# Deferring the last row's sum of squares from the end of the first mixer into the start of the second mixer's input stage

A Trainium2 kernel in raw Bass, reviewed for correctness before it was run.

## The reference

~~~python
import jax, jax.numpy as jnp
from jax import lax
import numpy as np
D_MODEL = 1024
BATCH = 1
SEQ = 512
DEPTH = 2
DEC_BATCH = 1
DEC_SEQ = 512
PAST_LEN = 128
N_MIXERS = 2
RMS_EPS = 1e-6
NEG_BIG = -1e30
A_GROUPS = ((128, 1), (512, 4), (2048, 16))
A_HEADS = 8
A_HEAD_DIM = 128
A_GROUP_WIDTH = A_HEADS * A_HEAD_DIM
A_BRANCH = A_GROUP_WIDTH
A_IN = len(A_GROUPS) * 3 * A_GROUP_WIDTH + A_BRANCH
ALIBI_MAX_EXP = 8.0
B_HEADS = 16
B_NOPE = 64
B_ROPE = 32
B_V = 64
B_Q_LORA = 384
B_KV_LORA = 256
B_BRANCH = B_HEADS * B_V
B_IN = B_Q_LORA + B_KV_LORA + B_ROPE + B_BRANCH
ROPE_THETA = 10000.0
Q_BLOCK = 128
kernel_name = "hybrid_dilated_mla_encoder"
def rms_norm(x, g):
    xf = x.astype(jnp.float32)
    y = xf * lax.rsqrt(jnp.mean(xf * xf, axis=-1, keepdims=True) + RMS_EPS)
    return (y * g.astype(jnp.float32)).astype(x.dtype)
def alibi_slopes(n):
    return (2.0 ** (-ALIBI_MAX_EXP * np.arange(1, n + 1) / n)).astype(np.float32)
def dilated_window_attention(q, k, v, slopes, window, dilation):
    B, S, H, dh = q.shape
    radius = (window // 2) // dilation
    blk = radius
    L = S // dilation
    nb = -(-L // blk)
    Lp = nb * blk
    def to_sub(t, pad_lo, pad_hi):
        t = t.reshape(B, L, dilation, H, dh).transpose(0, 2, 3, 1, 4)
        t = jnp.pad(t, ((0, 0), (0, 0), (0, 0), (pad_lo, pad_hi), (0, 0)))
        return t.reshape(B, dilation, H, -1, blk, dh)
    qb = to_sub(q, 0, Lp - L)
    kb = to_sub(k, blk, Lp - L + blk)
    vb = to_sub(v, blk, Lp - L + blk)
    scale = dh ** -0.5
    s = jnp.concatenate(
        [jnp.einsum('brhnqd,brhnkd->brhnqk', qb, kb[:, :, :, c:c + nb]) for c in range(3)],
        axis=-1).astype(jnp.float32) * scale
    i = np.arange(blk)[:, None]
    j = np.arange(3 * blk)[None, :]
    delta = j - blk - i
    u_q = np.arange(nb)[:, None, None] * blk + i[None]
    u_k = u_q + delta[None]
    valid = (np.abs(delta) <= radius)[None] & (u_k >= 0) & (u_k < L)
    bias = (-slopes[:, None, None] * (np.abs(delta) * dilation)[None]).astype(np.float32)
    s = s + jnp.asarray(bias)[:, None]
    s = jnp.where(jnp.asarray(valid), s, NEG_BIG)
    lse = jax.nn.logsumexp(s, axis=-1)
    p = jnp.exp(s - lse[..., None]).astype(v.dtype)
    o = sum(jnp.einsum('brhnqk,brhnkd->brhnqd', p[..., c * blk:(c + 1) * blk],
                       vb[:, :, :, c:c + nb]) for c in range(3))
    def from_sub(t):
        t = t.reshape(B, dilation, H, Lp, -1)[:, :, :, :L]
        return t.transpose(0, 3, 1, 2, 4).reshape(B, S, H, -1)
    return from_sub(o), from_sub(lse[..., None])[..., 0]
def dilated_mixer(h, w_in, w_out):
    B, S, _ = h.shape
    proj = h @ w_in
    gw = A_GROUP_WIDTH
    slopes = alibi_slopes(len(A_GROUPS) * A_HEADS).reshape(len(A_GROUPS), A_HEADS)
    outs, lses = [], []
    for g, (window, dil) in enumerate(A_GROUPS):
        base = 3 * gw * g
        q, k, v = (proj[..., base + n * gw: base + (n + 1) * gw].reshape(B, S, A_HEADS, A_HEAD_DIM)
                   for n in range(3))
        o, lse = dilated_window_attention(q, k, v, slopes[g], window, dil)
        outs.append(o)
        lses.append(lse)
    wts = jax.nn.softmax(jnp.stack(lses), axis=0)
    o = jnp.sum(wts[..., None] * jnp.stack(outs).astype(jnp.float32), axis=0)
    gate = proj[..., -A_BRANCH:]
    y = o.reshape(B, S, A_BRANCH).astype(h.dtype) * jax.nn.silu(gate)
    return y @ w_out
def rope_tables(S):
    inv_freq = (ROPE_THETA ** (-np.arange(0, B_ROPE, 2) / B_ROPE)).astype(np.float32)
    ang = jnp.arange(S, dtype=jnp.float32)[:, None] * jnp.asarray(inv_freq)[None, :]
    return jnp.cos(ang), jnp.sin(ang)
def apply_rope(x, cos, sin):
    xf = x.astype(jnp.float32)
    half = xf.shape[-1] // 2
    x1, x2 = xf[..., :half], xf[..., half:]
    c, s = cos[None, :, None, :], sin[None, :, None, :]
    return jnp.concatenate([x1 * c - x2 * s, x1 * s + x2 * c], axis=-1).astype(x.dtype)
def blockwise_attention(q, k, v):
    B, S, H, dq = q.shape
    scale = dq ** -0.5
    qb = q.reshape(B, S // Q_BLOCK, Q_BLOCK, H, dq).transpose(1, 0, 2, 3, 4)
    def one_block(qblk):
        s = jnp.einsum('bqhd,bkhd->bhqk', qblk, k).astype(jnp.float32) * scale
        p = jax.nn.softmax(s, axis=-1).astype(v.dtype)
        return jnp.einsum('bhqk,bkhd->bqhd', p, v)
    o = lax.map(one_block, qb)
    return o.transpose(1, 0, 2, 3, 4).reshape(B, S, H, -1)
def mla_mixer(h, w_in, q_norm_g, w_q_up, kv_norm_g, w_kv_up, w_out):
    B, S, _ = h.shape
    proj = h @ w_in
    c_q, c_kv, k_rope, gate = jnp.split(
        proj, [B_Q_LORA, B_Q_LORA + B_KV_LORA, B_Q_LORA + B_KV_LORA + B_ROPE], axis=-1)
    q = (rms_norm(c_q, q_norm_g) @ w_q_up).reshape(B, S, B_HEADS, B_NOPE + B_ROPE)
    kv = (rms_norm(c_kv, kv_norm_g) @ w_kv_up).reshape(B, S, B_HEADS, B_NOPE + B_V)
    cos, sin = rope_tables(S)
    q_rope = apply_rope(q[..., B_NOPE:], cos, sin)
    k_rope = apply_rope(k_rope[:, :, None, :], cos, sin)
    qf = jnp.concatenate([q[..., :B_NOPE], q_rope], axis=-1)
    kf = jnp.concatenate([kv[..., :B_NOPE], jnp.broadcast_to(k_rope, (B, S, B_HEADS, B_ROPE))], axis=-1)
    o = blockwise_attention(qf, kf, kv[..., B_NOPE:])
    y = o.reshape(B, S, B_BRANCH) * jax.nn.silu(gate)
    return y @ w_out
def encoder_trunk(x, norm_g, a_w_in, a_w_out, b_w_in, b_q_norm_g, b_w_q_up,
                  b_kv_norm_g, b_w_kv_up, b_w_out, final_norm_g):
    for i in range(DEPTH):
        h = rms_norm(x, norm_g[i])
        j = i // N_MIXERS
        if i % N_MIXERS == 0:
            y = dilated_mixer(h, a_w_in[j], a_w_out[j])
        else:
            y = mla_mixer(h, b_w_in[j], b_q_norm_g[j], b_w_q_up[j],
                          b_kv_norm_g[j], b_w_kv_up[j], b_w_out[j])
        x = x + y
    return rms_norm(x, final_norm_g)
def setup_inputs(seed: int = 0) -> dict:
    key = jax.random.key(seed)
    ks = jax.random.split(key, 13)
    n_a = (DEPTH + 1) // 2
    n_b = DEPTH // 2
    f32 = jnp.float32
    def nrm(k, shape, scale):
        return jax.random.normal(k, shape, f32) * scale
    return {
        "x_prompt": nrm(ks[0], (BATCH, SEQ, D_MODEL), 1.0),
        "x_sample": nrm(ks[1], (DEC_BATCH, DEC_SEQ, D_MODEL), 1.0),
        "norm_g": 1.0 + nrm(ks[2], (DEPTH, D_MODEL), 0.01),
        "a_w_in": nrm(ks[3], (n_a, D_MODEL, A_IN), D_MODEL ** -0.5),
        "a_w_out": nrm(ks[4], (n_a, A_BRANCH, D_MODEL), A_BRANCH ** -0.5),
        "b_w_in": nrm(ks[5], (n_b, D_MODEL, B_IN), D_MODEL ** -0.5),
        "b_q_norm_g": 1.0 + nrm(ks[6], (n_b, B_Q_LORA), 0.01),
        "b_w_q_up": nrm(ks[7], (n_b, B_Q_LORA, B_HEADS * (B_NOPE + B_ROPE)), B_Q_LORA ** -0.5),
        "b_kv_norm_g": 1.0 + nrm(ks[8], (n_b, B_KV_LORA), 0.01),
        "b_w_kv_up": nrm(ks[9], (n_b, B_KV_LORA, B_HEADS * (B_NOPE + B_V)), B_KV_LORA ** -0.5),
        "b_w_out": nrm(ks[10], (n_b, B_BRANCH, D_MODEL), B_BRANCH ** -0.5),
        "final_norm_g": 1.0 + nrm(ks[11], (D_MODEL,), 0.01),
    }
def reference(x_prompt, x_sample, norm_g, a_w_in, a_w_out, b_w_in, b_q_norm_g,
              b_w_q_up, b_kv_norm_g, b_w_kv_up, b_w_out, final_norm_g):
    y_prompt = encoder_trunk(x_prompt, norm_g, a_w_in, a_w_out, b_w_in, b_q_norm_g,
                             b_w_q_up, b_kv_norm_g, b_w_kv_up, b_w_out, final_norm_g)
    y_sample = encoder_trunk(x_sample, norm_g, a_w_in, a_w_out, b_w_in, b_q_norm_g,
                             b_w_q_up, b_kv_norm_g, b_w_kv_up, b_w_out, final_norm_g)
    return (y_prompt, y_sample)
_drawn_inputs = setup_inputs
def setup_inputs(seed=0):
    import zlib
    import numpy as np
    out = dict(_drawn_inputs(seed))
    spreads = {}
    factors = {'norm_g': 8.0, 'b_q_norm_g': 8.0, 'b_kv_norm_g': 8.0, 'final_norm_g': 5.65}
    for name, (base, spread) in spreads.items():
        noise = np.random.default_rng([zlib.crc32(name.encode()), seed]).standard_normal(out[name].shape)
        drawn = base * np.exp(spread * noise) if base else spread * noise
        out[name] = __import__('jax').numpy.asarray(drawn.astype(out[name].dtype))
    for name, factor in factors.items():
        out[name] = (out[name] * factor).astype(out[name].dtype)
    return out
~~~

## The kernel before

This version passed the check below.

Parts that the change does not touch are left out, as marked.

~~~python
from contextlib import ExitStack
import concourse.bass as bass
from concourse import mybir
F32 = mybir.dt.float32
F32R = mybir.dt.float32r
ALU = mybir.AluOpType
ACT = mybir.ActivationFunctionType
AX = mybir.AxisListType
P = 128
D = 1024
KT = D // P
S = 512
NB = 2
QT = S // P
NT = NB * QT
HALF = D // 2
RMS_EPS = 1e-6
A_HEADS = 8
A_DIM = 128
A_SCALE = float(A_DIM) ** -0.5
HI, LO = 0, 1
SPLIT_PRODUCT = ((HI, HI), (HI, LO), (LO, HI))
PROJ = ["q0", "k0", "v0", "q1", "k1", "q2", "k2", "v1", "gate", "v2"]
OUT_ROWS = 2 * NT
def is_first(h):
    return isinstance(h, int) and h == 0
def is_past(h):
    return isinstance(h, int) and h == A_HEADS
def block_slot(name):
    return PROJ.index(name) % 2
def proj_no(h, name):
    return h * len(PROJ) + PROJ.index(name)
NORM_TURNS = NB * KT
TURNS = {"v2": 0, "p": 2, "v0": 10, "v1": 12}
TURNS_FIRST = {"v0": 0, "v1": 2}
def turn_no(h, kind, n):
    if is_first(h):
        return NORM_TURNS + TURNS_FIRST[kind] + n
    return h * 14 + NORM_TURNS - 10 + TURNS[kind] + n
SUMS = {"s0": 0, "s1": 4, "s2": 8}
SUMS_OF_HEAD = 12
def sum_no(h, kind, n):
    return h * SUMS_OF_HEAD + SUMS[kind] + n
def sum_slot(kind, n):
    return (SUMS[kind] + n) % 2
ROW_SLOTS = [("k1", 0), ("k1", 1), ("q2", 0), ("q2", 1), ("k2", 0), ("k2", 1), ("v1", 0), ("v1", 1)]
def rows_beside(name, b):
    at = ROW_SLOTS.index((name, b))
    return [(r, r // NT, r % NT) for r in (2 * at, 2 * at + 1)]
def last_row(r):
    return r, r % 2, r // 2
LAST_TURNS = [("v2", 0), ("v2", 1), ("turn", 0, 0), ("turn", 0, 1), ("weigh", 0, 0), ("turn", 0, 2), ("weigh", 0, 1),
              ("turn", 0, 3), ("weigh", 0, 2), ("turn", 1, 0), ("weigh", 0, 3), ("gated", 0), ("turn", 1, 1),
              ("weigh", 1, 0), ("turn", 1, 2), ("row", 0), ("row", 1), ("weigh", 1, 1), ("turn", 1, 3),
              ("row", 2), ("row", 3), ("weigh", 1, 2), ("row", 4), ("weigh", 1, 3), ("gated", 1),
              ("square", 0), ("row", 5), ("row", 6), ("row", 7), ("square", 1), ("square", 2), ("square", 3)]
for i_last in range(NT // 2, NT):
    LAST_TURNS += [("row", 2 * i_last), ("row", 2 * i_last + 1), ("square", i_last)]
    if i_last == NT // 2 + 1:
        LAST_TURNS += [("rate", 0)]
def row_no(h, r):
    return h * OUT_ROWS - OUT_ROWS + r
def turn_slot(h, kind, n):
    return ((TURNS_FIRST if is_first(h) else TURNS)[kind] + n) % 2
def key_chunk(v, c):
    if c in (0, QT):
        return v.rearrange("p (j s w) -> p s j w", j=QT, w=16)[:, 0:8:7]
    return v.rearrange("p (j u) -> p j u", j=QT)[:, :, 32 * c - 16:32 * c + 16]
def block_major(v, ps):
    return v.rearrange("p (t j w) -> p j t w", t=QT, j=QT), ps.rearrange("p (j t w) -> p j t w", t=QT, j=QT)
def chunk_major(v, ps):
    inner = (v[:, P:].rearrange("p (c j w) -> p j c w", c=QT - 1, j=QT),
             ps.rearrange("p (j u) -> p j u", j=QT)[:, :, 16:P - 16].rearrange("p j (c w) -> p j c w", w=32))
    ends = (v[:, 0:P].rearrange("p (s j w) -> p s j w", s=2, j=QT), key_chunk(ps, 0))
    return inner, ends
BETWEEN = {
    ("q0", 0): (("v2", 0), ("v2", 1)),
    ("k0", 0): (("turn", 0, 0), ("turn", 0, 1)),
    ("k0", 1): (("weigh", 0, 0), ("turn", 0, 2), ("weigh", 0, 1), ("turn", 0, 3)),
    ("v0", 0): (("weigh", 0, 2), ("weigh", 0, 3), ("turn", 1, 0), ("turn", 1, 1)),
    ("v0", 1): (("weigh", 1, 0), ("turn", 1, 2), ("weigh", 1, 1), ("turn", 1, 3)),
    ("q1", 0): (("weigh", 1, 2), ("weigh", 1, 3)),
}
GATED = {("v0", 0): 0, ("q1", 0): 1}
DVE_STEPS = 17
CHUNK_QUERIES = {1: ((0, 1), (1, 0)), 2: ((1, 1), (2, 0)), 3: ((2, 1), (3, 0)), 0: ((0, 0), (3, 1))}
def stage_a(nc, io, X, after, ident, minus_half, x_loaded):
    with ExitStack() as ctx:
        def sb(name, shape, dt=F32):
            return ctx.enter_context(nc.sbuf_tensor(name, shape, dt))
        def sem(name):
            return ctx.enter_context(nc.semaphore(name))
# ... lines 93 to 107 left out
        g_col = sb("g_col", [P, KT])
        ss = sb("ss", [P, NT])
        ms = sb("ms", [P, NT])
        rstd = sb("rstd", [P, NT])
        st_blk = sb("st_blk", [P, NB, QT, 2])
        st_tile = sb("st_tile", [P, NB, QT, 2])
# ... lines 114 to 120 left out
        bank = [ctx.enter_context(nc.psum_tensor(f"bankA{i}", [P, S], F32)) for i in range(8)]
# ... lines 122 to 125 left out
        squared = sem("squared")
        mean_ready = sem("mean_ready")
        rstd_ready = sem("rstd_ready")
        x_scaled = sem("x_scaled")
        raw_loaded = [sem(f"raw_loaded{i}") for i in range(2)]
        bias_loaded = sem("bias_loaded")
# ... lines 132 to 202 left out
        def _(pool):
            for b in range(NB):
                cols = slice(b * QT, (b + 1) * QT)
                pool.wait_ge(mean_ready, b + 1)
                pool.tensor_tensor(rstd[:, cols], ms[:, cols], minus_half[:, cols], ALU.pow).then_inc(rstd_ready, 1)
                if b == 0:
                    pool.wait_ge(w_hi, 1)
# ... lines 210 to 219 left out
            with pool.Fori(1, A_HEADS) as h:
                weigh_probs(h)
            pool.wait_ge(mean_ready, NB + 1)
            pool.tensor_tensor(after["rstd"][:, 0:QT], after["ms"][:, 0:QT], minus_half[:, 0:QT],
                               ALU.pow).then_inc(rstd_ready, 1)
            pool.wait_ge(rstd_ready, NB + 1)
        @block.scalar
        def _(act):
            spare = [val[part][:].rearrange("p g b t c -> p g (b t c)") for part in (HI, LO)]
            junk = [scaled_x[:, j, :] for j in range(QT)] + [spare[j // 3][:, j % 3, :] for j in range(QT)]
            def square(i):
                act.wait_ge(x_loaded[i], 16)
                act.activation(junk[i], X[:, i, :], ACT.Square, accum_out=ss[:, i:i + 1]).then_inc(squared, 1)
            def norm_turn(b, k):
                n = b * KT + k
# ... lines 235 to 278 left out
            def exps(h, g, bs):
                for b in bs:
                    act.wait_ge(negmax_ready, h * 3 + 1 + (0 if g == 0 else 1 + b))
                    st = st_blk if g == 0 else st_dil
                    for t in range(QT):
                        ins = act.activation(prob[:, g, b, t, :], prob[:, g, b, t, :], ACT.Exp,
                                             bias=negmax[:, g, b, t:t + 1], scale=A_SCALE,
                                             accum_out=st[:, b, t, 1:2])
                    if not (g == 0 and b == 0):
                        ins.then_inc(exp_done, 1)
# ... lines 289 to 291 left out
            for i in range(QT):
                square(i)
            split_weights(0, "q0")
            square(QT)
            square(QT + 1)
            act.wait_ge(g_loaded, 16)
            for k in range(KT):
                norm_turn(0, k)
                if k in (1, 3):
                    square(QT + 2 + k // 2)
            split_weights(0, "k0")
            for k in range(KT):
# ... lines 304 to 350 left out
            def last_square(i):
# ... lines 352 to 354 left out
                if i >= QT:
                    act.wait_ge(row_squared, i - QT + 1)
                act.activation(scaled_x[:, i % QT, :], X[:, i, :], ACT.Square,
                               accum_out=after["ss"][:, i:i + 1]).then_inc(row_squared, 1)
            for step in LAST_TURNS:
                if step[0] == "gated":
                    take_gated(A_HEADS, step[1])
                elif step[0] == "square":
                    last_square(step[1])
                else:
                    stand_between(A_HEADS, step)
        @block.vector
        def _(dve):
            def rate(b):
                cols = slice(b * QT, (b + 1) * QT)
                dve.wait_ge(squared, (b + 1) * QT)
                dve.tensor_scalar(ms[:, cols], ss[:, cols], 1.0 / D, RMS_EPS, ALU.mult, ALU.add).then_inc(mean_ready, 1)
            def scale(b, c):
                cols = slice(c * HALF, (c + 1) * HALF)
                if b:
                    dve.wait_ge(turned, (c + 1) * KT // 2)
                for j in range(QT):
                    i = b * QT + j
                    ins = dve.tensor_scalar(scaled_x[:, j, cols], X[:, i, cols], rstd[:, i:i + 1], None, ALU.mult)
                ins.then_inc(x_scaled, 1)
            def norm_turn(b, k):
                n = b * KT + k
                cols = slice(b * S, (b + 1) * S)
                dve.wait_ge(turn_hi, n + 1)
                dve.scalar_tensor_tensor(hT[LO][:, k, cols], norm_ps[n % 4][:, :], g_col[:, k:k + 1],
                                         hT[HI][:, k, cols], ALU.mult, ALU.subtract).then_inc(turn_taken, 1)
            rate(0)
            dve.wait_ge(rstd_ready, 1)
            scale(0, 0)
            scale(0, 1)
            dve.wait_ge(g_loaded, 16)
            for k in range(KT):
                norm_turn(0, k)
                if k == 4:
                    rate(1)
            dve.wait_ge(rstd_ready, 2)
            scale(1, 0)
            scale(1, 1)
# ... lines 398 to 571 left out
            head(A_HEADS - 1)
            for step in LAST_TURNS:
                if step[0] == "gated":
                    take_gated(A_HEADS, step[1])
                elif step[0] == "row":
                    add_rows(A_HEADS, [last_row(step[1])], row_ps)
                elif step[0] == "rate":
                    dve.wait_ge(row_squared, QT)
                    dve.tensor_scalar(after["ms"][:, 0:QT], after["ss"][:, 0:QT], 1.0 / D, RMS_EPS, ALU.mult,
                                      ALU.add).then_inc(mean_ready, 1)
                else:
                    stand_between(A_HEADS, step)
        @block.tensor
        def _(pe):
            def norm_turns(b, ks):
                for k in ks:
                    n = b * KT + k
                    if k % (KT // 2) == 0:
                        pe.wait_ge(x_scaled, 2 * b + k // (KT // 2) + 1)
                    if n >= 4:
                        pe.wait_ge(turn_taken, n - 3)
# ... lines 593 to 734 left out
            head(A_HEADS - 1)
            for step in LAST_TURNS:
                if step[0] == "row":
                    output(A_HEADS, [last_row(step[1])], row_ps)
                else:
                    stand_between(A_HEADS, step)
B_HEADS = 16
B_PAIRS = B_HEADS // 2
B_NOPE, B_ROPE, B_V = 64, 32, 64
B_QK = B_NOPE + B_ROPE
B_SCALE = float(B_QK) ** -0.5
CQ, CKV = 384, 256
KQ, KKV = CQ // P, CKV // P
GATES = (3, 4, 5, 6, 0, 1, 2, 7)
def stage_b_in(nc, io, X, after, ident, minus_half, keep):
    cT, kT, gateT = keep["cT"], keep["kT"], keep["gateT"]
    with ExitStack() as ctx:
        def sb(name, shape, dt=F32):
            return ctx.enter_context(nc.sbuf_tensor(name, shape, dt))
        def sem(name):
            return ctx.enter_context(nc.semaphore(name))
        hT = [sb(f"hTb{s}", [P, KT, NB * S], F32R) for s in "hl"]
        w = [sb(f"wb{s}", [P, KT * (CKV + B_ROPE) + KT * P], F32R) for s in "hl"]
        scratch = gateT[:].rearrange("p m t -> p (m t)")
        scaled_x = scratch[:, 0:QT * D].rearrange("p (j d) -> p j d", j=QT)
        early = sb("early", [P, QT * CQ])
        raw = scratch[:, QT * D:QT * D + KT * CQ]
        g_col = sb("gb_col", [P, KT])
        gq_col = sb("gq_col", [P, KQ])
        gkv_col = sb("gkv_col", [P, KKV])
        rope_tab = sb("rope_tab", [P, 2, QT, B_ROPE // 2])
        key_rope = scratch[:, 7 * D:8 * D].rearrange("p (i c) -> p i c", i=NT)
        spare = raw[:, KT * (CKV + B_ROPE):]
        rot = spare[:, 0:4 * QT * B_ROPE // 2].rearrange("p (m j c) -> p m j c", m=4, j=QT)
        kr_raw = spare[:, 4 * QT * B_ROPE // 2:4 * QT * B_ROPE // 2 + NT * B_ROPE].rearrange("p (i c) -> p i c", i=NT)
        ss, ms, rstd = after["ss"], after["ms"], after["rstd"]
        stat = sb("stat", [P, 3, 2, NT])
        bank, ring_done = keep["bank"], keep["ring_done"]
        proj_ps, turn_ps = bank[0:4], bank[4:8]
        small_loaded = sem("b_small_loaded")
        next_loaded = sem("b_next_loaded")
        raw_loaded = sem("b_raw_loaded")
        mean_ready = sem("b_mean_ready")
        rstd_ready = sem("b_rstd_ready")
        x_scaled = sem("b_x_scaled")
        turned = sem("b_turned")
        turn_hi = sem("b_turn_hi")
        turn_taken = sem("b_turn_taken")
        w_hi = sem("b_w_hi")
        w_split = sem("b_w_split")
        lat_done = sem("b_lat_done")
        lat_squared = sem("b_lat_squared")
        lat_mean = sem("b_lat_mean")
        lat_rstd = sem("b_lat_rstd")
        lat_taken = sem("b_lat_taken")
        zeroed = sem("b_zeroed")
        rope_step = sem("b_rope_step")
        rope_done = sem("b_rope_done")
        graw_loaded = [sem(f"b_graw_loaded{i}") for i in range(KT)]
        g_hi = sem("b_g_hi")
        g_split, g_split_next = sem("b_g_split"), sem("b_g_split_next")
        gate_done = sem("b_gate_done")
        gate_exp = sem("b_gate_exp")
        gate_step = sem("b_gate_step")
        gate_taken = sem("b_gate_taken")
        first_hi, first_split = sem("b_first_hi"), sem("b_first_split")
        widths = (CQ, CKV + B_ROPE)
        ktiles = (KQ, KKV)
        TQ, TKV = NORM_TURNS, NORM_TURNS + NB * KQ
        TR = TKV + NB * KKV
        gate_at = (KT * widths[1], 0)
        first_q = slice(KT * P, KT * P + KQ * 2 * P)
        first_kv = slice(KT * P + KQ * 2 * P, KT * P + (KQ + KKV) * 2 * P)
        def gw(part, g, k):
            at = gate_at[g % 2] + k * P
            return w[part][:, at:at + P]
        def gw_all(part, g):
            return w[part][:, gate_at[g % 2]:gate_at[g % 2] + KT * P]
        def latent(c, i):
            wide, j = (CQ, CKV)[c], i % QT
            if i < QT:
                return early[:, j * wide:(j + 1) * wide]
            at = c * QT * CQ + j * wide
            return scratch[:, at:at + wide]
        block = ctx.enter_context(nc.Block())
        @block.sync
        def _(sp):
            sp.dma_start(raw[:, :], io["b_w_cq"]).then_inc(raw_loaded, 16)
            for dst, name in ((g_col, "g1"), (gq_col, "gq"), (gkv_col, "gkv")):
                sp.dma_start(dst[:, :], io[name]).then_inc(small_loaded, 16)
            sp.dma_start(rope_tab[:].rearrange("p a j c -> p (a j c)"), io["rope_tok"]).then_inc(small_loaded, 16)
            def load_gate(n):
                sp.dma_start(gateT[:, n, :], io["b_w_gate"][n]).then_inc(graw_loaded[n], 16)
            sp.wait_ge(w_split, KT)
            sp.dma_start(raw[:, 0:KT * widths[1]], io["b_w_ckv"]).then_inc(raw_loaded, 16)
            sp.wait_ge(turned, NORM_TURNS)
            load_gate(3)
            sp.dma_start(keep["raw_kv"][:, :], io["b_w_kv"][0]).then_inc(next_loaded, 16)
            sp.dma_start(keep["raw_q"][:, :], io["b_w_q"][0]).then_inc(next_loaded, 16)
            sp.wait_ge(w_split, 2 * KT)
            load_gate(4)
            load_gate(5)
            sp.wait_ge(rope_done, NB)
            load_gate(6)
            sp.wait_ge(turned, TR)
            for n in range(3):
                load_gate(n)
            sp.wait_ge(turned, TR + NB)
            load_gate(7)
            sp.wait_ge(next_loaded, 32)
        @block.gpsimd
        def _(pool):
            cols = slice(QT, 2 * QT)
            pool.wait_ge(mean_ready, 1)
            pool.tensor_tensor(rstd[:, cols], ms[:, cols], minus_half[:, cols], ALU.pow).then_inc(rstd_ready, 1)
            pool.memset(key_rope, 0.0).then_inc(zeroed, 1)
            pool.wait_ge(zeroed, 1)
            for k in range(KT):
                cols = slice(k * CQ, (k + 1) * CQ)
                pool.wait_ge(w_hi, k + 1)
                pool.tensor_tensor(w[LO][:, cols], raw[:, cols], w[HI][:, cols], ALU.subtract).then_inc(w_split, 1)
            for n in range(2 * NT):
                c, i = divmod(n, NT)
                pool.wait_ge(lat_mean, n + 1)
                pool.tensor_tensor(stat[:, 2, c, i:i + 1], stat[:, 1, c, i:i + 1], minus_half[:, 0:1],
                                   ALU.pow).then_inc(lat_rstd, 1)
            for g in range(2, KT):
                pool.wait_ge(g_hi, g + 1)
                pool.tensor_tensor(gw_all(LO, g), gateT[:, GATES[g], :], gw_all(HI, g),
                                   ALU.subtract).then_inc(g_split_next, 1)
                if g == 4:
                    for n, (raw_first, cols) in enumerate(((keep["raw_q"], first_q), (keep["raw_kv"], first_kv))):
                        pool.wait_ge(first_hi, n + 1)
                        pool.tensor_tensor(w[LO][:, cols], raw_first[:, :], w[HI][:, cols],
                                           ALU.subtract).then_inc(first_split, 1)
        @block.scalar
        def _(act):
            def split_w(c, k):
                act.wait_ge(raw_loaded, 16 * (c + 1))
                cols = slice(k * widths[c], (k + 1) * widths[c])
                act.activation(w[HI][:, cols], raw[:, cols], ACT.Copy).then_inc(w_hi, 1)
            def turn(n, dst, scale=None):
                act.wait_ge(turned, n + 1)
                if scale is None:
                    act.activation(dst, turn_ps[n % 4][:, :], ACT.Copy).then_inc(turn_hi, 1)
                else:
                    act.activation(dst, turn_ps[n % 4][:, :], ACT.Copy, scale=scale).then_inc(turn_hi, 1)
            def norm_turn(b, k):
                turn(b * KT + k, hT[HI][:, k, b * S:(b + 1) * S], g_col[:, k:k + 1])
            def square(c, i):
                n = c * NT + i
                act.wait_ge(lat_done, n + 1)
                cols = (CQ, CKV)[c]
                act.activation(latent(c, i), proj_ps[n % 4][:, 0:cols], ACT.Square,
                               accum_out=stat[:, 0, c, i:i + 1]).then_inc(lat_squared, 1)
            def latent_turn(c, b, k):
                turn((TQ, TKV)[c] + b * ktiles[c] + k, cT[c][HI][:, k, b * S:(b + 1) * S],
                     (gq_col, gkv_col)[c][:, k:k + 1])
            def split_gate(g):
                act.wait_ge(graw_loaded[GATES[g]], 16)
                if g < 2:
                    act.wait_ge(lat_done, (g + 1) * NT)
                else:
                    act.wait_ge(gate_done, 2 * (g - 1))
                act.activation(gw_all(HI, g), gateT[:, GATES[g], :], ACT.Copy).then_inc(g_hi, 1)
            act.wait_ge(small_loaded, 64)
            for k in range(KT):
                norm_turn(0, k)
                split_w(0, k)
            square(0, 0)
            square(0, 1)
            for k in range(4):
                norm_turn(1, k)
            square(0, 2)
            for k in range(4, KT):
                norm_turn(1, k)
            for i in range(3, NT - 1):
                square(0, i)
            act.wait_ge(lat_done, NT)
            for k in range(KT):
                split_w(1, k)
            square(0, NT - 1)
            for k in range(KQ):
                latent_turn(0, 0, k)
            for i in range(NT):
                square(1, i)
                if i == 2:
                    split_gate(0)
            split_gate(1)
            for c in range(2):
                for b in range(NB):
                    for k in range(ktiles[c]):
                        if c or b:
                            latent_turn(c, b, k)
            for b in range(NB):
                n = TR + b
                act.wait_ge(turned, n + 1)
                for par in range(2):
                    ins = act.activation(kT[HI][B_NOPE:B_QK, par, b, :], turn_ps[n % 4][B_NOPE:B_QK, :], ACT.Copy)
                ins.then_inc(turn_hi, 1)
            for n in range(KT):
                for b in range(NB):
                    act.wait_ge(gate_done, 2 * n + b + 1)
                    act.activation(gateT[:, GATES[n], b * S:(b + 1) * S], proj_ps[(2 * n + b) % 4][:, :], ACT.Exp,
# ... lines 939 to 946 left out
        def _(dve):
            def rate(b):
                cols = slice(b * QT, (b + 1) * QT)
                dve.tensor_scalar(ms[:, cols], ss[:, cols], 1.0 / D, RMS_EPS, ALU.mult, ALU.add).then_inc(mean_ready, 1)
            def scale(b, c):
                cols = slice(c * HALF, (c + 1) * HALF)
                if b:
                    dve.wait_ge(turned, (c + 1) * KT // 2)
                for j in range(QT):
                    i = b * QT + j
                    ins = dve.tensor_scalar(scaled_x[:, j, cols], X[:, i, cols], rstd[:, i:i + 1], None, ALU.mult)
                ins.then_inc(x_scaled, 1)
            def split_w(c, k):
                cols = slice(k * widths[c], (k + 1) * widths[c])
                dve.wait_ge(w_hi, c * KT + k + 1)
                dve.tensor_tensor(w[LO][:, cols], raw[:, cols], w[HI][:, cols], ALU.subtract).then_inc(w_split, 1)
            def turn(n, hi, lo, scale):
                dve.wait_ge(turn_hi, n + 1)
                dve.scalar_tensor_tensor(lo, turn_ps[n % 4][:, :], scale, hi, ALU.mult,
                                         ALU.subtract).then_inc(turn_taken, 1)
            def norm_turn(b, k):
                cols = slice(b * S, (b + 1) * S)
                turn(b * KT + k, hT[HI][:, k, cols], hT[LO][:, k, cols], g_col[:, k:k + 1])
            def normalize(c, i):
                n, cols = c * NT + i, (CQ, CKV)[c]
                dve.wait_ge(lat_squared, n + 1)
                dve.tensor_scalar(stat[:, 1, c, i:i + 1], stat[:, 0, c, i:i + 1], 1.0 / cols, RMS_EPS,
                                  ALU.mult, ALU.add).then_inc(lat_mean, 1)
                if c == 1:
                    dve.tensor_copy(kr_raw[:, i, :], proj_ps[n % 4][:, CKV:CKV + B_ROPE])
                dve.wait_ge(lat_rstd, n + 1)
                dve.tensor_scalar(latent(c, i), proj_ps[n % 4][:, 0:cols], stat[:, 2, c, i:i + 1],
                                  None, ALU.mult).then_inc(lat_taken, 1)
            def latent_turn(c, b, k):
                tok = slice(b * S, (b + 1) * S)
                turn((TQ, TKV)[c] + b * ktiles[c] + k, cT[c][HI][:, k, tok], cT[c][LO][:, k, tok],
                     (gq_col, gkv_col)[c][:, k:k + 1])
            def split_gate(g):
                dve.wait_ge(g_hi, g + 1)
                dve.tensor_tensor(gw_all(LO, g), gateT[:, GATES[g], :], gw_all(HI, g), ALU.subtract).then_inc(g_split, 1)
            rate(1)
            scale(0, 0)
            scale(0, 1)
            dve.wait_ge(small_loaded, 64)
            for k in range(KT):
                norm_turn(0, k)
            dve.wait_ge(rstd_ready, 1)
            scale(1, 0)
            scale(1, 1)
            normalize(0, 0)
            normalize(0, 1)
            for k in range(4):
                norm_turn(1, k)
            normalize(0, 2)
            for k in range(4, KT):
                norm_turn(1, k)
            for i in range(3, NT - 1):
                normalize(0, i)
            dve.wait_ge(w_split, KT)
            for k in range(KT):
                split_w(1, k)
            normalize(0, NT - 1)
            for k in range(KQ):
                latent_turn(0, 0, k)
            for i in range(NT):
                normalize(1, i)
                if i == 2:
                    split_gate(0)
            split_gate(1)
            dve.wait_ge(lat_taken, 2 * NT)
            dve.wait_ge(zeroed, 1)
            half = B_ROPE // 2
            for b in range(NB):
                x1 = kr_raw[:, b * QT:(b + 1) * QT, 0:half]
                x2 = kr_raw[:, b * QT:(b + 1) * QT, half:B_ROPE]
                cos, sin = rope_tab[:, 0], rope_tab[:, 1]
                if b:
                    dve.wait_ge(rope_done, b)
                for m, (x, tab) in enumerate(((x1, cos), (x2, sin), (x1, sin), (x2, cos))):
                    ins = dve.tensor_tensor(rot[:, m], x, tab, ALU.mult)
                ins.then_inc(rope_step, 1)
# ... lines 1028 to 1054 left out
        def _(pe):
# ... lines 1056 to 1061 left out
            def norm_turns(b, c):
                pe.wait_ge(x_scaled, 2 * b + c + 1)
                for k in range(c * KT // 2, (c + 1) * KT // 2):
                    turn(b * KT + k, [scaled_x[:, j, k * P:(k + 1) * P] for j in range(QT)])
# ... lines 1066 to 1137 left out
UNITS = ((0, 0), (0, 1), (1, 0), (1, 1))
ORDER = [
# ... lines 1140 to 1158 left out
LAST_KV = [s for s in ORDER if s[0] in ("k_up", "v_up")][-1]
LAST_Q = [s for s in ORDER if s[0] == "q_up"][-1]
# ... lines 1161 to 1164 left out
FINAL = [
# ... lines 1166 to 1183 left out
    ("turn", 3, 2), ("weigh", 3, 1), ("turn", 3, 3), ("own", 0), ("own", 8), ("weigh", 3, 2), ("weigh", 3, 3),
    ("own", 1), ("fold", 3), ("own", 9), ("own", 2), ("y", 3), ("square", 0), ("own", 10), ("own", 3), ("square", 1),
    ("square", 2), ("own", 11), ("square", 3), ("own", 4), ("own", 12), ("square", 4), ("own", 5), ("rate", 0, 4),
    ("own", 13), ("square", 5), ("own", 6), ("final", 0), ("final", 1), ("own", 14), ("own", 7), ("own", 15),
    ("final", 2), ("square", 6), ("rate", 4, 6), ("final", 3), ("square", 7), ("rate", 6, 8), ("final", 4),
    ("final", 5), ("final", 6), ("final", 7),
]
RATES = [s for s in FINAL if s[0] == "rate"]
RING = 5
EARLY = [("q_up", 0, 0), ("k_up", 0), ("q_up", 0, 1), ("k_up", 1), ("v_up", 0)]
USERS = ("k_up", "q_up", "v_up", "score", "out", "own")
TURNERS = ("turn", "v_turn")
# ... lines 1196 to 1212 left out
def stage_b_heads(nc, io, X, ident, minus_half, keep):
    cT, kT, gateT = keep["cT"], keep["kT"], keep["gateT"]
    with ExitStack() as ctx:
        def sb(name, shape, dt=F32):
            return ctx.enter_context(nc.sbuf_tensor(name, shape, dt))
        def sem(name):
            return ctx.enter_context(nc.semaphore(name))
# ... lines 1220 to 1235 left out
        inv = sb("inv", [P, 4, QT])
        ss, ms, rstd = sb("ssf", [P, NT]), sb("msf", [P, NT]), sb("rstdf", [P, NT])
        g_row = prob[:, 0, 0:2, :].rearrange("p t c -> p (t c)")
        junk = prob[:, 0, 2:4, :].rearrange("p t c -> p (t c)")
# ... lines 1240 to 1253 left out
        y_ready, y_hi, y_split = sem("yb_ready"), sem("yb_hi"), sem("yb_split")
        g_loaded, squared, mean_ready = sem("f_g_loaded"), sem("f_squared"), sem("f_mean_ready")
        rstd_ready, row_ready, stored = sem("f_rstd_ready"), sem("f_row_ready"), sem("f_stored")
        def unit(p, u):
            return p * 4 + u
# ... lines 1259 to 1299 left out
        def _(pool):
# ... lines 1301 to 1305 left out
            def body(p, steps):
                for s in steps:
# ... lines 1308 to 1346 left out
                    elif s[0] == "y" and not by_vector(p, s[1]):
# ... lines 1348 to 1353 left out
                        pool.wait_ge(y_split, n + 1)
                    elif s[0] == "rate":
                        cols = slice(s[1], s[2])
                        pool.wait_ge(mean_ready, RATES.index(s) + 1)
                        pool.tensor_tensor(rstd[:, cols], ms[:, cols], minus_half[:, cols],
                                           ALU.pow).then_inc(rstd_ready, 1)
                        pool.wait_ge(rstd_ready, RATES.index(s) + 1)
            run(body)(pool)
        @block.scalar
        def _(act):
# ... lines 1364 to 1369 left out
            def body(p, steps):
                for s in steps:
# ... lines 1372 to 1412 left out
                    elif s[0] == "exp":
# ... lines 1414 to 1417 left out
                        act.activation(prob[:, u % 2, t, :], ps[:, :], ACT.Exp, bias=negmax[:, u, t:t + 1],
                                       accum_out=total[:, u, t:t + 1]).then_inc(ring_taken[slot], 1)
                    elif s[0] == "norm" and s[2] == QT - 1:
                        u, t = s[1:]
# ... lines 1422 to 1428 left out
                    elif s[0] == "fold":
                        N = unit(p, s[1])
# ... lines 1431 to 1434 left out
                    elif s[0] == "y":
                        N = unit(p, s[1])
# ... lines 1437 to 1441 left out
                        act.activation(yT[HI][rows, b, :], y[rows, b, :], ACT.Copy).then_inc(y_hi, 1)
                    elif s[0] == "square":
                        i = s[1]
                        _, slot, used = ring(p, ("own", NT + i))
# ... lines 1446 to 1448 left out
                        else:
                            act.wait_ge(squared, i)
                        act.activation(junk, X[:, i, :], ACT.Square, accum_out=ss[:, i:i + 1]).then_inc(squared, 1)
            run(body)(act)
        @block.vector
        def _(dve):
            dve.wait_ge(table_loaded, 16)
            def body(p, steps):
                for s in steps:
# ... lines 1458 to 1471 left out
                    elif s[0] == "q_up":
                        hd, b = s[1:]
                        N = unit(p, 2 * hd + b)
# ... lines 1475 to 1507 left out
                    elif s[0] == "fold":
                        N = unit(p, s[1])
# ... lines 1510 to 1519 left out
                    elif s[0] == "y" and by_vector(p, s[1]):
                        N = unit(p, s[1])
# ... lines 1522 to 1528 left out
                    elif s[0] in ("out", "own"):
# ... lines 1530 to 1532 left out
                        dve.tensor_tensor(X[:, i, cols], ps[:, :], X[:, i, cols], ALU.add).then_inc(ring_taken[slot], 1)
                    elif s[0] == "rate":
                        cols = slice(s[1], s[2])
                        dve.wait_ge(squared, s[2])
                        dve.tensor_scalar(ms[:, cols], ss[:, cols], 1.0 / D, RMS_EPS, ALU.mult,
                                          ALU.add).then_inc(mean_ready, 1)
                    elif s[0] == "final":
                        i = s[1]
                        dve.wait_ge(rstd_ready, len([r for r in RATES if r[1] <= i]))
                        if i == 0:
                            dve.wait_ge(g_loaded, 16)
                        dve.scalar_tensor_tensor(X[:, i, :], X[:, i, :], rstd[:, i:i + 1], g_row, ALU.mult,
                                                 ALU.mult).then_inc(row_ready, 1)
            run(body)(dve)
        @block.tensor
        def _(pe):
# ... lines 1549 to 1552 left out
            def body(p, steps):
                first = isinstance(p, int) and p == 0
                for s in steps:
# ... lines 1556 to 1626 left out
                    elif s[0] == "weigh":
                        u, kb = s[1:]
                        N = unit(p, u)
# ... lines 1630 to 1655 left out
def constants(nc, io, X, ident, minus_half, x_loaded):
    with nc.semaphore("filled") as filled, nc.Block() as block:
# ... lines 1658 to 1662 left out
        def _(pool):
            pool.memset(minus_half[:, :], -0.5).then_inc(filled, 1)
            pool.memset(ident[:, :], 0.0).then_inc(filled, 1)
            pool.wait_ge(filled, 2)
# ... lines 1667 to 1669 left out
def build(nc, io):
    with ExitStack() as ctx:
        X = ctx.enter_context(nc.sbuf_tensor("X", [P, NT, D], F32))
        ident = ctx.enter_context(nc.sbuf_tensor("ident", [P, P], F32))
        minus_half = ctx.enter_context(nc.sbuf_tensor("minus_half", [P, NT], F32))
        after = {n: ctx.enter_context(nc.sbuf_tensor(f"row_{n}", [P, NT], F32)) for n in ("ss", "ms", "rstd")}
        x_loaded = [ctx.enter_context(nc.semaphore(f"x_loaded{i}")) for i in range(NT)]
        constants(nc, io, X, ident, minus_half, x_loaded)
        stage_a(nc, io, X, after, ident, minus_half, x_loaded)
        with ExitStack() as inner:
            def sb(name, shape, dt):
                return inner.enter_context(nc.sbuf_tensor(name, shape, dt))
            keep = {
# ... lines 1683 to 1685 left out
                "bank": [inner.enter_context(nc.psum_tensor(f"bankB{i}", [P, S], F32)) for i in range(8)],
                "ring_done": inner.enter_context(nc.semaphore("ring_done")),
                "raw_kv": sb("raw_kv", [P, KKV * 2 * P], F32),
                "raw_q": sb("raw_q", [P, KQ * 2 * P], F32),
            }
            stage_b_in(nc, io, X, after, ident, minus_half, keep)
            stage_b_heads(nc, io, X, ident, minus_half, keep)
def _alibi():
    import numpy as np
# ... lines 1695 to 1727 left out
def kernel(**inputs):
# ... lines 1729 to 1764 left out
    io = {n: nc.dram_tensor(n, a.shape, F32, kind="ExternalInput").ap() for n, a in arrays.items()}
    for n in ("y_prompt", "y_sample"):
        io[n] = nc.dram_tensor(n, (1, S, D), F32, kind="ExternalOutput").ap()
# ... lines 1768 to 1771 left out
~~~

## The change

The first mixer used to end with ScalarE squaring row tile 7, which held up the change of stage. The change drops that last square from `LAST_TURNS` and runs it in `stage_b_in`, after the first block's turns and weight splits, with `early` as its throwaway output. VectorE's `rate(1)` now waits for a new semaphore `x_squared`. GpSimd's power step for block 1 moves behind its weight splits, so that they are not held up by the later mean.

~~~diff
--- before.py
+++ after.py
@@ -54,9 +54,11 @@
               ("weigh", 1, 0), ("turn", 1, 2), ("row", 0), ("row", 1), ("weigh", 1, 1), ("turn", 1, 3),
               ("row", 2), ("row", 3), ("weigh", 1, 2), ("row", 4), ("weigh", 1, 3), ("gated", 1),
               ("square", 0), ("row", 5), ("row", 6), ("row", 7), ("square", 1), ("square", 2), ("square", 3)]
 for i_last in range(NT // 2, NT):
-    LAST_TURNS += [("row", 2 * i_last), ("row", 2 * i_last + 1), ("square", i_last)]
+    LAST_TURNS += [("row", 2 * i_last), ("row", 2 * i_last + 1)]
+    if i_last < NT - 1:
+        LAST_TURNS += [("square", i_last)]
     if i_last == NT // 2 + 1:
         LAST_TURNS += [("rate", 0)]
 def row_no(h, r):
     return h * OUT_ROWS - OUT_ROWS + r
@@ -775,9 +777,9 @@
         next_loaded = sem("b_next_loaded")
         raw_loaded = sem("b_raw_loaded")
         mean_ready = sem("b_mean_ready")
         rstd_ready = sem("b_rstd_ready")
-        x_scaled = sem("b_x_scaled")
+        x_scaled, x_squared = sem("b_x_scaled"), sem("b_x_squared")
         turned = sem("b_turned")
         turn_hi = sem("b_turn_hi")
         turn_taken = sem("b_turn_taken")
         w_hi = sem("b_w_hi")
@@ -843,17 +845,17 @@
             load_gate(7)
             sp.wait_ge(next_loaded, 32)
         @block.gpsimd
         def _(pool):
-            cols = slice(QT, 2 * QT)
-            pool.wait_ge(mean_ready, 1)
-            pool.tensor_tensor(rstd[:, cols], ms[:, cols], minus_half[:, cols], ALU.pow).then_inc(rstd_ready, 1)
             pool.memset(key_rope, 0.0).then_inc(zeroed, 1)
             pool.wait_ge(zeroed, 1)
             for k in range(KT):
                 cols = slice(k * CQ, (k + 1) * CQ)
                 pool.wait_ge(w_hi, k + 1)
                 pool.tensor_tensor(w[LO][:, cols], raw[:, cols], w[HI][:, cols], ALU.subtract).then_inc(w_split, 1)
+            cols = slice(QT, 2 * QT)
+            pool.wait_ge(mean_ready, 1)
+            pool.tensor_tensor(rstd[:, cols], ms[:, cols], minus_half[:, cols], ALU.pow).then_inc(rstd_ready, 1)
             for n in range(2 * NT):
                 c, i = divmod(n, NT)
                 pool.wait_ge(lat_mean, n + 1)
                 pool.tensor_tensor(stat[:, 2, c, i:i + 1], stat[:, 1, c, i:i + 1], minus_half[:, 0:1],
@@ -900,8 +902,10 @@
             act.wait_ge(small_loaded, 64)
             for k in range(KT):
                 norm_turn(0, k)
                 split_w(0, k)
+            act.activation(early[:, 0:D], X[:, NT - 1, :], ACT.Square,
+                           accum_out=ss[:, NT - 1:NT]).then_inc(x_squared, 1)
             square(0, 0)
             square(0, 1)
             for k in range(4):
                 norm_turn(1, k)
@@ -983,14 +987,15 @@
                      (gq_col, gkv_col)[c][:, k:k + 1])
             def split_gate(g):
                 dve.wait_ge(g_hi, g + 1)
                 dve.tensor_tensor(gw_all(LO, g), gateT[:, GATES[g], :], gw_all(HI, g), ALU.subtract).then_inc(g_split, 1)
-            rate(1)
             scale(0, 0)
             scale(0, 1)
             dve.wait_ge(small_loaded, 64)
             for k in range(KT):
                 norm_turn(0, k)
+            dve.wait_ge(x_squared, 1)
+            rate(1)
             dve.wait_ge(rstd_ready, 1)
             scale(1, 0)
             scale(1, 1)
             normalize(0, 0)
~~~

## The check

The check is the build for the chip, then a run in the instruction-level simulator with its race detector on. The run must end, and the outputs must be finite and agree with the reference within bounds. The ways it can end:

A. it passes
B. a data race: two accesses to the same memory (SBUF, PSUM or DRAM) that nothing orders, a PSUM bank conflict among them
C. a semaphore race: a wait that different increments can meet, or an increment or clear that is not ordered with a wait and can change what the wait sees
D. deadlock or hang: instructions wait on each other for ever, whether the build finds the cycle, the simulator stops, or the run times out
E. NaN or inf turns up in an output or on the way
F. wrong values: finite, but they differ from the reference by more than the check allows
G. a read of memory that was never written or still holds another tile's data, or an access out of bounds
H. the build refuses the kernel: no space, an operand or instruction that the hardware rules do not allow, or a check of the builder such as low-precision accumulation
I. the chip stops the program with an error

## The review, before the run

**Stage A after the removal.** `row_squared` now reaches 7. The visible waits ask for at most `QT` = 4 in the `rate` step, and for `i - QT + 1` = 3 at i = 6. Nothing shown needs an eighth increment.

**X[:, 7, :].** VectorE's last row additions write it and ScalarE now reads it in the next block. Before the square, ScalarE has passed `act.wait_ge(turned, n + 1)` up to 8. That follows PE's wait on `x_scaled`, which VectorE raises after those additions. Nothing in `stage_b_in` shown writes X. Safe.

**ss, ms, rstd.** Columns 4 to 6 of `ss` come from stage A, across the block boundary that the old `rate(1)` already relied on. Column 7 is covered by `dve.wait_ge(x_squared, 1)`. `scale(0, c)` reads `rstd` columns 0 to 3, while GpSimd writes columns 4 to 7. Safe.

**Deadlock.** The chain is ScalarE's square, `x_squared`, `rate(1)`, `mean_ready`, GpSimd's pow, `rstd_ready`, `scale(1, c)`. GpSimd reaches the pow after eight splits, which need `w_hi` = 8. ScalarE issues those eight before the square. Its `norm_turn(0, k)` needs only block 0's scaling and VectorE's `norm_turn(0, k)`, both ahead of the new wait. The first `lat_mean` comes after `scale(1, 1)`, so the later GpSimd loop is fed too. No cycle.

**GpSimd's memset.** It no longer follows `mean_ready`. `key_rope` is `scratch[:, 7168:8192]`, `raw` ends at 4096 + 3072 = 7168, and `scaled_x` ends at 4096. No overlap.

**early.** It is 4 × 384 = 1536 floats wide, so `early[:, 0:D]` is within bounds. It is not idle scratch, though. `latent(0, 0)` is `early[:, 0:384]`, `latent(0, 1)` is `early[:, 384:768]` and `latent(0, 2)` is `early[:, 768:1152]`. The next ScalarE instructions, `square(0, 0)` and `square(0, 1)`, write the first two ranges, all inside the 1024 columns that the new Square writes.

The only wait between them is `act.wait_ge(lat_done, n + 1)`. The first latent projection on PE needs block 0's `hT` and the eight `w_split` increments. Those come from `split_w(0, 7)`, which ScalarE issued before the new Square. So `lat_done` = 1 does not imply that the Square has completed. ScalarE itself never waits on `x_squared`.

Program order alone is not what this kernel trusts. `last_square` uses `act.wait_ge(row_squared, i - QT + 1)`, ScalarE waiting on its own increment before it reuses a junk tile. The final squares use `act.wait_ge(squared, i)` around the single `junk`. Stage A gives its eight first squares eight separate junk areas. The new reuse has no such wait, so it is a write after write with nothing to order it.

`square(0, 2)` is covered: it follows `norm_turn(1, 0..3)`, which depends on `scale(1, 0)` and hence on `x_squared`. `normalize` is covered by VectorE's own wait on `x_squared`.

**What could save it.** PE's order is not shown. If PE ran `norm_turns(1, 0)` before the first latent projection, `lat_done` would follow `x_scaled` = 3 and hence `x_squared`. ScalarE and VectorE both take latents 0 and 1 before the turns of block 1, so PE most likely does too.

**Numerics.** The same sum is taken over the same data. The overwritten bytes are junk that `normalize` replaces, so the values would most likely agree even with the overlap.

**Least trust:** `act.activation(early[:, 0:D], ...)` followed directly by `square(0, 0)`.

Chances: A 26%, B 66%, C 2%, D 2%, E 1%, F 1%, G 1%, H 1%, I 0%.

Forecast: B

## The result

The version failed with a data race.

~~~text
RaceCondition: Single-core race (core 0)
WRITE(early) without proper synchronization with prior op WRITE(early) which is Activation instruction #576, but this WRITE is only synchronized with Activation instructions through #575.
Prior Instruction I-5784 : ACT Activation out=[dt.float32@early_set:[[1536, 128], [1, 1024]], dt.float32@row_ss_set+7:[[8, 128], [1, 1]]] in=[dt.float32@X_set+7168:[[8192, 128], [1, 1024]], 0, 1, 0] func=ActivationFunctionType.Square  update:S[b_x_squared]++1
Current Instruction I-5786 : ACT Activation wait:S[b_lat_done]>=1 out=[dt.float32@early_set:[[1536, 128], [1, 384]], dt.float32@stat_set:[[48, 128], [1, 1]]] in=[dt.float32@bankB0_set:[[512, 128], [1, 384]], 0, 1, 0] func=ActivationFunctionType.Square  update:S[b_lat_squared]++1
~~~

## The repair

A later version passed the same check. Against the failing version:

~~~diff
--- before.py
+++ after.py
@@ -899,18 +899,19 @@
                 else:
                     act.wait_ge(gate_done, 2 * (g - 1))
                 act.activation(gw_all(HI, g), gateT[:, GATES[g], :], ACT.Copy).then_inc(g_hi, 1)
             act.wait_ge(small_loaded, 64)
             for k in range(KT):
                 norm_turn(0, k)
                 split_w(0, k)
             act.activation(early[:, 0:D], X[:, NT - 1, :], ACT.Square,
                            accum_out=ss[:, NT - 1:NT]).then_inc(x_squared, 1)
+            act.wait_ge(x_squared, 1)
             square(0, 0)
             square(0, 1)
             for k in range(4):
                 norm_turn(1, k)
             square(0, 2)
             for k in range(4, KT):
                 norm_turn(1, k)
             for i in range(3, NT - 1):
                 square(0, i)
~~~

## Why

The fault is the reuse of `early` by two neighbouring ScalarE instructions. The change adds `act.activation(early[:, 0:D], X[:, NT - 1, :], ACT.Square, ...)` directly before `square(0, 0)`. The first writes columns 0 to 1023 of `early`. The second writes `latent(0, 0)`, which for i = 0 and `wide` = 384 is `early[:, 0:384]`. So the second write lies wholly inside the first.

The tool text gives both ranges. The prior instruction writes `early_set:[[1536, 128], [1, 1024]]` and the current one writes `early_set:[[1536, 128], [1, 384]]`. The prior one is marked `update:S[b_x_squared]++1`, which only the new Square carries. The current one updates `b_lat_squared` and waits for `S[b_lat_done]>=1`, which is `square(0, 0)` with n = 0.

That wait on `lat_done` is the only one between the two writes. PE's code for it is left out, but the wait guards the read of `proj_ps`, so PE raises it for the first latent projection, which uses the `w` parts. The last split ScalarE produces for them is `split_w(0, 7)`, issued just before the new Square. `lat_done` can therefore vouch for ScalarE's work up to that split and, unless PE makes the block 1 turns first, no further. This fits the message: the write "is only synchronized with Activation instructions through #575", and the Square is #576.

The semaphore that marks the end of the Square is `x_squared`. In the failing version only VectorE waits on it, before `rate(1)`. That orders `scale(1, 0)` and what depends on it, but nothing makes `square(0, 0)` on ScalarE wait for any of that. The detector did not accept program order on one engine as an order between completed writes, and the older code shown does not rely on it when it reuses a throwaway tile: `last_square` waits on `row_squared` before it reuses a tile.

The repair adds one line, `act.wait_ge(x_squared, 1)`, between the Square and `square(0, 0)`. ScalarE now holds the second write until the first has finished. This is a cure, since it creates the missing order instead of hiding the overlap. It also covers `square(0, 1)`, which writes columns 384 to 767. `square(0, 2)`, whose columns 768 to 1151 overlap the Square's last 256, was already ordered through `scale(1, 0)`. The wait cannot hang on its own, because the increment comes from the instruction just before it on the same engine and no decrement of `x_squared` is shown.

Two other edits of the change play no part in the race: the shortened `LAST_TURNS` and the move of `rate(1)`. They stand unchanged in the version that passed.

The evidence does not settle whether `square(0, 1)` would have been reported next, since the run stopped at the first race. Nor does it show what the added wait costs in time.

## On a chip

Most likely no wrong output: both writes into `early` are throwaway squares, their sums go to different tensors (`row_ss` and `stat`), and `normalize` overwrites the latent columns only after VectorE has waited on both `x_squared` and `lat_squared`. This rests on the code alone; nothing shown measures two unordered ScalarE writes to the same bytes on a chip.

## The review in hindsight

The review was right and named the exact pair. The deciding step was to work out that `latent(0, 0)` and `latent(0, 1)` lie inside `early[:, 0:D]`, then to follow `lat_done` back to `split_w(0, 7)` and see that it stops one instruction short of the Square. The tool's "through #575" against #576 is that same argument.

The one open point was PE's order, which the review marked as not shown and inferred from the order in which ScalarE and VectorE take latents 0 and 1. The run confirmed the inference: if PE had made the block 1 turns first, `lat_done` would have carried `x_squared` with it. Its expectation that the values would agree anyway is not tested, because the run stopped at the race.

## What to carry to other kernels

When a throwaway output is placed in a buffer that looks idle, list every alias of that buffer and check the very next writers on the same engine, not only the readers. For each wait in front of the second write, trace which instruction of the first engine it really vouches for; a wait on another engine's semaphore may reach back only to an earlier instruction. In this run the race detector reported two ScalarE writes to the same bytes that no semaphore ordered, although neither value is ever used.
